# A change to a kernel

A Trainium2 kernel in Tile. Each change is traced through the code before it is run; then its result is given, and at the end why.

## The inputs

From the reference program:

~~~python
D_MODEL = 1024
BATCH = 1
SEQ = 512
DEPTH = 2
GRID_W = 64
CTX_LEN = 256
D_MIX = D_MODEL
BRANCH_W = D_MIX // 2
A_HEADS = 8
A_QK = BRANCH_W // (2 * A_HEADS)
A_V = 2 * A_QK
CONV_W = 3
C_HEADS = 8
C_HEAD_DIM = BRANCH_W // C_HEADS
NA_KH = 8
NA_KW = 16
D_GROUPS = 8
D_GROUP_W = BRANCH_W // D_GROUPS
Q_BLOCK = 128
ROPE_BASE = 10000.0
EPS = 1e-6
N_EVEN = (DEPTH + 1) // 2
N_ODD = DEPTH // 2
EVEN_IN = 8 * BRANCH_W
ODD_IN = 6 * BRANCH_W
DEPTH_2 = 1
SSD_HEADS = 8
SSD_HEAD_DIM = 64
SSD_D = SSD_HEADS * SSD_HEAD_DIM
SSD_GROUPS = 2
SSD_STATE = 128
SSD_CONV = 4
SSD_CHUNK = 128
SSD_CONV_DIM = SSD_D + 2 * SSD_GROUPS * SSD_STATE
SSD_COLS = SSD_D + SSD_CONV_DIM + SSD_HEADS
RWKV_HEADS = 8
RWKV_HEAD_DIM = 64
RWKV_D = RWKV_HEADS * RWKV_HEAD_DIM
DECAY_LORA = 64
AAA_LORA = 64
GATE_LORA = 128
RWKV_COLS = 3 * RWKV_D + DECAY_LORA + AAA_LORA + GATE_LORA
RWKV_GN_EPS = 64e-5
D_MIX_2 = SSD_D + RWKV_D
D_IN = SSD_COLS + RWKV_COLS
D_FF = 2816
FFN_CONV = 3
NORM_EPS = 1e-6
def setup_inputs(seed=0):
    out = dict(first_inputs(seed))
    for name, value in second_inputs(seed + 1).items():
        if name != "x":
            out[name + "_2"] = value
    return out
def setup_inputs(seed=0):
    import zlib
    import numpy as np
    out = dict(_drawn_inputs(seed))
    spreads = {}
    factors = {'lam_a': 8.0,
     'rpb_c': 6.343,
     'ssd_conv_b_2': 3.525,
     'ssd_d_2': 3.027,
     'rwkv_w2_2': 8.0,
     'rwkv_a0_2': 4.118,
     'rwkv_k_k_2': 3.667,
     'rwkv_k_a_2': 2.803,
     'rwkv_ln_w_2': 3.634,
     'rwkv_ln_b_2': 8.0,
     'ffn_conv_b_2': 3.793}
    for name, (base, spread) in spreads.items():
        noise = np.random.default_rng([zlib.crc32(name.encode()), seed]).standard_normal(out[name].shape)
        drawn = base * np.exp(spread * noise) if base else spread * noise
        out[name] = __import__('jax').numpy.asarray(drawn.astype(out[name].dtype))
    for name, factor in factors.items():
        out[name] = (out[name] * factor).astype(out[name].dtype)
    return out
~~~

## The kernel

This version passes the check below. Parts that the changes do not touch are left out, as marked.

~~~python
import math
import numpy as np
import concourse.bass as bass
import concourse.tile as tile
from concourse import mybir
F32 = mybir.dt.float32
F32R = mybir.dt.float32r
BF16 = mybir.dt.bfloat16
AF = mybir.ActivationFunctionType
ALU = mybir.AluOpType
AX = mybir.AxisListType
PSUM = bass.MemoryType.PSUM
P = 128
T = 512
L = 256
TA = T + L
EPS = 1e-6
PV = {}
_n = 0
for _name, _w in (
    ("npre0", 8), ("bmod0", 16), ("bmod1", 16), ("npre1", 8), ("pmix", 8), ("pffn", 8), ("subln", 1), ("conv", 12),
    ("scw", 32), ("scb", 8), ("snorm", 4), ("sd", 4), ("mu", 14), ("w0", 4), ("a0", 4),
# ... lines 23 to 26 left out
NPV = _n
def f32(ap):
    return ap.bitcast(F32)
def chain(gens):
    for g in gens:
        yield from g
def drain(g):
    for _ in g:
        pass
def mix(a, b):
    for t in a:
        yield t
        u = next(b, None)
        if u is not None:
            yield u
    yield from b
def weave(main, fill, all=True):
    left = 0.0
    for need in main:
        if callable(need):
            while not need():
                t = next(fill)
                left -= t[0] if isinstance(t, tuple) else t
            continue
        left += need
        while left > 0:
            t = next(fill, None)
            if t is None:
                left = 0.0
            else:
                left -= t[0] if isinstance(t, tuple) else t
    if all:
        drain(fill)
class Sched:
    def __init__(self):
        self.now = 0.0
    def until(self, t):
        return 0.0, max(0.0, t - self.now)
    def run(self, lanes, fill, ratio=0.0):
        owed, cur, ready, free = 0.0, None, {g: self.now for g in lanes}, self.now
        def step(g):
            t = next(g, None)
            if t is not None:
                pe, t = t if isinstance(t, tuple) else (0.0, t) if callable(t) else (t, 0.0)
                self.now += pe
                t = (pe, t if t is None or callable(t) else self.now + t)
            return t
        def can(r):
            return r() if callable(r) else r <= self.now
# ... lines 76 to 97 left out
class Part:
    def __init__(self, hi, lo, make=None):
        self.hl, self.make = (hi, lo), make
    def get(self):
        if self.make is not None:
            g, self.make = self.make, None
            drain(g)
        return self.hl
class Kern:
    q0, q1, q2, q3 = 4.2, 3.0, 0.8, 4.0
    l1, l2, lp, gs, gt, gz = 1.8, 0.6, 0.75, 0.9, 2.0, 2.0
    def __init__(self, tc, I, O, dbg):
        self.tc, self.nc, self.I, self.O, self.D = tc, tc.nc, I, O, dbg or {}
    def dbg(self, name, ap):
        if name in self.D:
            self.nc.sync.dma_start(self.D[name], ap)
    def wchunk(self, src, to=None):
        nc = self.nc
        raw = self.wp.tile([P, 1024], F32, name="wraw", bufs=2)
        nc.sync.dma_start(raw[:], src)
        hi, lo = to or (self.wp.tile([P, 1024], F32R, name="w" + s, bufs=2) for s in ("hi", "lo"))
        nc.scalar.copy(hi[:], raw[:])
        nc.vector.tensor_tensor(lo[:], raw[:], f32(hi[:]), op=ALU.subtract)
        return hi, lo
# ... lines 122 to 136 left out
    def part(self):
        return [self.ch.tile([P, 8, 256], F32R, name="ch", bufs=8) for _ in range(2)]
    def split(self, hi, lo, src):
        self.nc.scalar.copy(hi, src)
        self.nc.vector.tensor_tensor(lo, src, f32(hi), op=ALU.subtract)
    def setup(self, cp):
        nc, I = self.nc, self.I
        c = cp.tile([P, 8, 2], F32, name="c")
        nc.scalar.dma_start(c[:], I["cT"])
        self.pv = cp.tile([P, NPV], F32, name="pv")
        nc.scalar.dma_start(self.pv[:], I["pv"])
        self.idn = cp.tile([P, P], F32, name="idn")
        nc.scalar.dma_start(self.idn[:], I["idn"])
        self.sel = cp.tile([P, 2], F32, name="sel")
        nc.scalar.dma_start(self.sel[:], I["sel"])
        self.eps = cp.tile([P, 1], F32, name="eps")
        nc.vector.memset(self.eps[:], EPS)
        self.mhalf = cp.tile([P, 16], F32, name="mhalf")
        nc.vector.memset(self.mhalf[:], -0.5)
        self.bones = cp.tile([P, P], F32, name="bones")
# ... lines 157 to 159 left out
        one = cp.tile([P, 1], F32, name="one")
        nc.vector.memset(one[:], 1.0)
        self.ones = one[:].to_broadcast([P, P])
        th = cp.tile([P, 8, 2], F32, name="cth")
        nc.scalar.activation(th[:], c[:], AF.Tanh, scale=0.5)
        nc.vector.tensor_scalar(th[:], th[:], 0.5, 0.5, op0=ALU.mult, op1=ALU.add)
        self.sc = cp.tile([P, 8, 32], F32, name="silc")
        nc.vector.memset(self.sc[:], 0.0)
        nc.vector.tensor_tensor(self.sc[:, :, 0:2], th[:], c[:], op=ALU.mult)
    def pvc(self, name, j=0):
        o = PV[name] + j
        return self.pv[:, o:o + 1]
    def mod_row(self, l, g, bank, sp, raws, nraw):
        nc = self.nc
        row = sp("row")
        for m in range(2):
            acc = bank()
            for kk in range(2):
                raw = raws.tile([P, 1024], F32, name="wraw", bufs=nraw)
# ... lines 179 to 187 left out
    def rows(sp):
        return lambda name: sp.tile([P, 512], F32, name=name, bufs=2 if name == "gb" else 1)
    def mod_cols(self, l, vec, bank, sp, raws, nraw=2, halves=(0, 1)):
# ... lines 191 to 211 left out
    def gates(self, l, Gs, bank, sp, raws, nraw):
        nc = self.nc
        for h in range(2):
            for row in self.mod_row(l, 4 + h, bank, sp, raws, nraw):
                if isinstance(row, float):
                    yield row
            bm = sp("gb")
            nc.sync.dma_start(bm[:], self.I["bmod"][l:l + 1, 2048 + h * 512:2560 + h * 512].partition_broadcast(P))
            npo = sp("gb")
            nc.sync.dma_start(npo[:], self.I["npost"][l:l + 1, h * 512:(h + 1) * 512].partition_broadcast(P))
            for s, G in enumerate(Gs):
                pt = bank()
                nc.tensor.matmul(pt[:], self.sel[:, s:s + 1].to_broadcast([P, P]), row[:], start=True, stop=True)
                cs = slice(h * 512, (h + 1) * 512)
                nc.vector.tensor_tensor(G[:, cs], pt[:], bm[:], op=ALU.add)
                nc.vector.tensor_tensor(G[:, cs], G[:, cs], npo[:], op=ALU.mult)
                yield 0.9
    def rstd(self, sp, x, junk):
        nc = self.nc
        r = sp.tile([P, 1], F32, name="rstd", bufs=8)
        nc.scalar.activation(junk, x, AF.Square, scale=1.0 / 32, accum_out=r[:])
        nc.gpsimd.tensor_tensor(r[:], r[:], self.eps[:], op=ALU.add)
        nc.gpsimd.tensor_tensor(r[:], r[:], self.mhalf[:, 0:1], op=ALU.pow)
        return r
    def rsqrt_bc(self, sp, t, src, n, scale, add=None, least=None):
        nc = self.nc
        nc.vector.transpose(t[:, 0:n], src)
        r = sp.tile([P, 16], F32, name="rq", bufs=2)
        m = n // 32
        v = t[:, 0:n:32]
        if least is None:
            nc.vector.tensor_scalar(r[:, 0:m], v, scale, add, op0=ALU.mult, op1=ALU.add)
        else:
            nc.vector.tensor_scalar(r[:, 0:m], v, least, None, op0=ALU.max)
        nc.gpsimd.tensor_tensor(r[:, 0:m], r[:, 0:m], self.mhalf[:, 0:m], op=ALU.pow)
        nc.vector.transpose(t[:, 0:n].rearrange("p (m k) -> p m k", k=32), r[:, 0:m].unsqueeze(2).to_broadcast([P, m, 32]))
    def norm(self, x, y, sp):
        nc = self.nc
        r = self.rstd(sp, x, y)
        nc.scalar.activation(y, x, AF.Copy, scale=r[:])
    def norm_T(self, xs, tmp, bank, hl, scale, bias, j2s=range(4)):
        nc = self.nc
        hi, lo = hl
        for j2 in j2s:
            pt = bank()
            if bias is not None:
                uu = tmp()
            for jj in range(2):
                for i in range(2):
                    j = j2 * 2 + jj
                    nc.tensor.transpose(pt[:, jj * 256 + i * P:jj * 256 + (i + 1) * P], xs[:, i, j * P:(j + 1) * P], self.idn[:])
            for jj in range(2):
                j = j2 * 2 + jj
                src = pt[:, jj * 256:(jj + 1) * 256]
                if bias is None:
                    nc.scalar.activation(hi[:, j, :], src, AF.Copy, scale=scale(j))
                    nc.vector.scalar_tensor_tensor(lo[:, j, :], src, scale(j), f32(hi[:, j, :]), op0=ALU.mult, op1=ALU.subtract)
                else:
                    u = uu[:, jj * 256:(jj + 1) * 256]
                    nc.scalar.activation(hi[:, j, :], src, AF.Identity, scale=scale(j), bias=bias(j))
                    if j % 4 == 3:
                        nc.scalar.activation(u, src, AF.Identity, scale=scale(j), bias=bias(j))
                    else:
                        nc.vector.tensor_scalar(u, src, scale(j), bias(j), op0=ALU.mult, op1=ALU.add)
                    (nc.vector if j % 4 == 1 else nc.gpsimd).tensor_tensor(lo[:, j, :], u, f32(hi[:, j, :]), op=ALU.subtract)
            yield 0.45
    def out_proj(self, src, ks, tiles, pos, lhs, sp, done, last=4, extra=None):
        mm = self.nc.tensor.matmul
        def step(n, k, w, i, po):
            a, b = lhs(i, k)
            for h in range(2):
                cs = slice(h * 512, (h + 1) * 512)
                mm(po[:, cs], a, w[0][:, cs], start=(n == 0), stop=False)
                mm(po[:, cs], a, w[1][:, cs], start=False, stop=False)
                mm(po[:, cs], b, w[0][:, cs], start=False, stop=(n == len(ks) - 1))
        m = len(ks) - last
        for n in range(m):
            w = self.wchunk(src[ks[n]])
            for i, po in zip(tiles, pos):
                step(n, ks[n], w, i, po)
            yield 1.3 * len(tiles)
        ws, run = [], []
        for k in ks[m:]:
            if sp is None:
                t = self.ch.tile([P, 2, 1024], F32R, name="ch", bufs=8)
            else:
                t = sp.tile([P, 2, 1024], F32R, name="wl", bufs=last)
            ws.append(self.wchunk(src[k], (t[:, 0], t[:, 1])))
        for i, po in zip(tiles, pos):
            for n in range(last):
                step(m + n, ks[m + n], ws[n], i, po)
                yield 1.3
                if n and extra is not None:
                    extra(i)
            run.append(done(i, po))
            next(run[-1])
            if len(run) > 1:
                drain(run[-2])
            next(run[-1])
        drain(run[-1])
    def resid(self, sp, po, G, x, out):
        nc = self.nc
        t = sp.tile([P, 1024], F32, name="rt", bufs=3)
        r = self.rstd(sp, po[:], t[:])
        yield
        nc.vector.scalar_tensor_tensor(t[:], po[:], r[:], G, op0=ALU.mult, op1=ALU.mult)
        nc.vector.tensor_tensor(out, t[:], x, op=ALU.add)
        yield
    def xs_tile(self):
        return self.ch.tile([P, 2, 1024], F32, name="ch", bufs=8)
    def next_part(self, xs, scale, bias):
        def make():
            part.hl = self.part()
            yield from self.norm_T(xs, self.tr[0], self.tr[1], part.hl, scale, bias)
        part = Part(None, None, make())
        return part
    def early(self, pp, sp, xn, when):
        t = []
        def bank():
            if not t:
                t.append(pp.tile([P, 1024], F32, name="po"))
            t.append(None)
            return t[0][:, len(t) % 2 * 512:len(t) % 2 * 512 + 512]
        def extra(i):
            if i in when:
                self.tr = (lambda: sp.tile([P, 1024], F32, name="rt", bufs=3), bank)
                for _ in range(2):
                    next(xn[when[i]].make, None)
        return extra
    def layer0(self):
        tc, nc, I = self.tc, self.nc, self.I
        mm = nc.tensor.matmul
        cp = self.cp
        V_, S_, G_ = nc.vector, nc.scalar, nc.gpsimd
        nlam = cp.tile([P, 1], F32, name="nlam")
        lam_init = 0.8 - 0.6 * math.exp(-0.3 * 0)
        sub = cp.tile([P, 1], F32, name="sub")
        V_.tensor_scalar(sub[:], self.pvc("subln"), (1.0 - lam_init) * 0.5, None, op0=ALU.mult)
        vec0 = cp.tile([P, 2, 16], F32, name="vec0")
        vec1 = cp.tile([P, 2, 16], F32, name="vec1")
        self.vec1 = vec1
        xn = [Part(*self.part()) for _ in range(3)]
        xa = self.ch.tile([P, 4, 1024], F32, name="m16", bufs=1)
        xb = self.ch.tile([P, 2, 1024], F32, name="m8", bufs=1)
        xs = (xa[:, 0:2], xa[:, 2:4], xb)
        def trans(p, tmp, bank, j2s):
            s = p // 2
            return self.norm_T(xs[p], tmp, bank, xn[p].hl, lambda j: vec0[:, 0, j * 2 + s:j * 2 + s + 1],
                               lambda j: vec0[:, 1, j * 2 + s:j * 2 + s + 1], j2s)
        with tc.tile_pool(name="n0", bufs=1) as sp, tc.tile_pool(name="n0p", bufs=6, space=PSUM, reuse_waits="tile") as ps:
            bank = lambda: ps.tile([P, 512], F32, name="mm")
            for i in range(6):
                x = sp.tile([P, 1024], F32, name="x", bufs=6)
                nc.sync.dma_start(x[:], I["x"][i * P:(i + 1) * P] if i < 4 else I["ctx"][(i - 4) * P:(i - 3) * P])
                self.norm(x[:], xs[i // 2][:, i % 2], sp)
            for hf in range(2):
                drain(self.mod_cols(0, vec0, bank, self.rows(sp), sp, 12, (hf,)))
                if hf == 0:
                    for p in range(3):
                        drain(trans(p, lambda: sp.tile([P, 512], F32, name="nu", bufs=3), bank, (0, 1)))
            lam = sp.tile([P, 4, 32], F32, name="lam")
            S_.dma_start(lam[:], I["lam"].partition_broadcast(P))
            lp = sp.tile([P, 2, 32], F32, name="lp")
            ls = sp.tile([P, 2], F32, name="ls")
# ... lines 376 to 381 left out
        ap_ = tc.alloc_tile_pool(name="att0", bufs=1, reuse_waits="tile")
        scp = tc.alloc_tile_pool(name="sc0", bufs=2, space=PSUM, reuse_waits="tile")
        mp = tc.alloc_tile_pool(name="mm0", bufs=2, space=PSUM, reuse_waits="tile")
        avp = tc.alloc_tile_pool(name="av0", bufs=1, space=PSUM, reuse_waits="tile")
        sbank = lambda: scp.tile([P, 1024], F32, name="s")
        for p in range(3):
            xn[p].make = trans(p, lambda: ap_.tile([P, TA], F32, name="p1", bufs=2), sbank, (2, 3))
        rope = ap_.tile([P, 2, T], F32, name="rope")
        S_.dma_start(rope[:], I["rope"])
        scale = 32 ** -0.5
        def t3(name, n=TA, dt=F32, bufs=1):
            return ap_.tile([P, n], dt, name=name, bufs=bufs)
        def proj(ch):
            px = mp.tile([P, 512], F32, name="mm")
            pc = mp.tile([P, 512], F32, name="mm")
            yield from self.dense((I["wie"][ch], [(px[:, 0:256], xn[0]), (px[:, 256:512], xn[1]), (pc[:, 0:L], xn[2])]))
            return px, pc[:, 0:L]
        def qkproj(ch, order):
# ... lines 400 to 415 left out
            for h in range(2):
                s = ap_.tile([P, 2, TA], F32R, name="st" + order, bufs=4)
# ... lines 418 to 424 left out
        def gate(ch, g):
            px, pc = yield from proj(ch)
            S_.activation(g[:, 0:T], px[:], AF.Tanh, scale=0.5)
            S_.activation(g[:, T:], pc, AF.Tanh, scale=0.5)
            V_.scalar_tensor_tensor(g[:, 0:T], g[:, 0:T], 1.0, px[:], op0=ALU.add, op1=ALU.mult)
            V_.scalar_tensor_tensor(g[:, T:], g[:, T:], 1.0, pc, op0=ALU.add, op1=ALU.mult)
        units = {}
        now = []
        def att_proj(j):
            yield lambda: j < 2 or j - 1 in now
            Q = yield from qkproj(4 * j, "hhll")
            K = yield from qkproj(4 * j + 1, "hlhl")
# ... lines 437 to 440 left out
            vg = self.ch.tile([P, 2, 1024], F32, name="ch", bufs=8)
            V = vg[:, 0, 0:TA].rearrange("p (i c) -> p i c", c=P)
            g = vg[:, 1, 0:TA]
            yield from gate(4 * j + 3, g)
            for i0, n in ((0, 4), (4, 2)):
                pt = mp.tile([P, 512], F32, name="mm")
# ... lines 447 to 451 left out
        def scores(j, part, qi, h):
            Q, K = units[j][0:2]
            qt, w = (qi, TA) if part == 0 else (4 + qi, L)
            nm = ap_.tile([P, 2], F32, name="nm", bufs=4)
            sm = ap_.tile([P, 2], F32, name="sm", bufs=4)
            p = []
            for m in range(2):
# ... lines 459 to 466 left out
                pm = ap_.tile([P, TA], F32, name="p%d" % m, bufs=1 + m)
# ... lines 468 to 474 left out
        def transposes(pp, at, i0, n, eng):
            pt = avp.tile([P, 512], F32, name="tr")
            for i in range(n):
                nc.tensor.transpose(pt[:, i * P:(i + 1) * P], pp[:, (i0 + i) * P:(i0 + i + 1) * P], self.idn[:])
            eng(at[:, i0:i0 + n, :], pt[:, 0:n * P])
        def av(j, part, qi, AT, ov):
            V = units[j][2]
            n, k0 = (6, 0) if part == 0 else (2, 4)
            for i in range(n):
                for h in range(2):
                    mm(ov[h * 64:(h + 1) * 64, qi * P:(qi + 1) * P], V[:, k0 + i, h * 64:(h + 1) * 64],
                       AT[h][:, i, :], start=(i == 0), stop=(i == n - 1))
        def post(j, part, ov):
            g = units[j][3]
            c0, n = (0, T) if part == 0 else (T, L)
            sq = t3("sq", T)
            S_.activation(sq[:, 0:n], ov[:, 0:n], AF.Square)
            yield
            pm = avp.tile([P, 512], F32, name="tr")
            mm(pm[:, 0:n], self.bones[:], sq[:, 0:n], start=True, stop=True)
            self.rsqrt_bc(ap_, sq, pm[:, 0:n], n, 1.0 / 64, add=EPS)
            V_.scalar_tensor_tensor(sq[:, 0:n], ov[:, 0:n], sub[:], sq[:, 0:n], op0=ALU.mult, op1=ALU.mult)
            G_.tensor_tensor(mx[:, j, :] if part == 0 else mc[:, j, :], sq[:, 0:n], g[:, c0:c0 + n], op=ALU.mult)
        def att():
# ... lines 499 to 501 left out
            def ahead(n):
                nonlocal nxt, t
                if n < len(steps):
                    st = steps[n]
                    if st[1:] == (0, 0, 0):
                        yield lambda: st[0] in units
                        now.append(st[0])
                    nxt = scores(*st)
                    yield 0.22 if st[1] else 0.64
                    t = clk.now + (self.q1 if st[1] else self.q0)
            yield from ahead(0)
            for n, (j, part, qi, h) in enumerate(steps):
                yield clk.until(t)
                p = nxt
                at = ap_.tile([P, 6, P], F32, name="at", bufs=2)
# ... lines 517 to 520 left out
                for f in late:
                    yield clk.until(f[1])
                    next(f[0], None)
                late = []
                if part == 0:
# ... lines 526 to 530 left out
                if h:
                    yield clk.until(t0)
                    if qi == 0:
                        ov = avp.tile([P, 512], F32, name="av")
# ... lines 535 to 537 left out
                    if qi == 3 - 2 * part:
                        f = post(j, part, ov)
                        next(f)
                        late.append((f, clk.now + 1.2))
            for f in late:
                yield clk.until(f[1])
                next(f[0], None)
        def conv(j):
            px, pc = yield from proj(16 + 4 * j)
# ... lines 547 to 569 left out
        clk = Sched()
        drain(att_proj(0))
        mx = self.ch.tile([P, 8, T], F32, name="m16", bufs=1)
        mc = self.ch.tile([P, 8, L], F32, name="m8", bufs=1)
        mod = self.mod_cols(1, vec1, sbank, self.rows(ap_), self.wp)
        fill = [att_proj(1), conv(0), att_proj(2), conv(1), att_proj(3)]
        clk.run([att()], chain(fill + [mix(chain([conv(2), conv(3)]), mod)]))
        self.dbg("mx0", mx[:])
        self.dbg("mc0", mc[:])
# ... lines 579 to 581 left out
    def out0(self, mx, mc):
        tc, nc, I = self.tc, self.nc, self.I
        vec1 = self.vec1
        with tc.tile_pool(name="o0", bufs=1, reuse_waits="tile") as sp:
            Gs = [sp.tile([P, 1024], F32, name="G%d" % s) for s in range(2)]
            ks = (0, 1, 2, 4, 5, 6, 7, 3)
            mh = [None] * 3
            for p in (2, 0, 1):
                mh[p] = self.part()
                for j in ks:
                    self.split(mh[p][0][:, j], mh[p][1][:, j], mx[:, j, p * 256:(p + 1) * 256] if p < 2 else mc[:, j])
            x1 = self.ch.tile([P, 4, 1024], F32, name="m16", bufs=1)
            xn = [None] * 3
            xs = [None] * 3
            def lhs(i, k):
                return [t[:, k, (i % 2) * P:(i % 2 + 1) * P] for t in mh[i // 2]]
            def done(i, po):
                p, s = i // 2, 0 if i < 4 else 1
                x = sp.tile([P, 1024], F32, name="xr", bufs=3)
                nc.sync.dma_start(x[:], I["x"][i * P:(i + 1) * P] if i < 4 else I["ctx"][(i - 4) * P:(i - 3) * P])
                o = x1[:, i] if i < 4 else x[:]
                yield from self.resid(sp, po, Gs[s][:], x[:], o)
                if xs[p] is None:
                    xs[p] = self.xs_tile() if p < 2 else self.ch.tile([P, 2, 1024], F32, name="m8", bufs=1)
                self.norm(o, xs[p][:, i % 2], sp)
                if i % 2:
                    xn[p] = self.next_part(xs[p], lambda j: vec1[:, 0, j * 2 + s:j * 2 + s + 1],
                                           lambda j: vec1[:, 1, j * 2 + s:j * 2 + s + 1])
            with tc.tile_pool(name="o0q", bufs=4, space=PSUM, reuse_waits="tile") as ps, \
                    tc.tile_pool(name="o0p", bufs=2, space=PSUM, reuse_waits="tile") as pp:
                pos = [pp.tile([P, 1024], F32, name="po") for _ in range(2)]
                weave(self.out_proj(I["wout"][0], ks, (4, 5), pos, lhs, sp, done), self.gates(0, Gs, lambda: ps.tile([P, 512], F32, name="mm"), self.rows(sp), sp, 5))
            with tc.tile_pool(name="o0r", bufs=4, space=PSUM, reuse_waits="tile") as pp:
                pos = [pp.tile([P, 1024], F32, name="po") for _ in range(4)]
                drain(self.out_proj(I["wout"][0], ks, range(4), pos, lhs, sp, done, extra=self.early(pp, sp, xn, {2: 2, 3: 0})))
            self.dbg("x1", x1[:])
        return x1, xn
    WS = (0, 64, 192, 256)
    def layer1(self, xn, mx):
        tc, nc, I = self.tc, self.nc, self.I
        mm = nc.tensor.matmul
        V_, S_, G_ = nc.vector, nc.scalar, nc.gpsimd
        sp = tc.alloc_tile_pool(name="att1", bufs=1, reuse_waits="tile")
        scp = tc.alloc_tile_pool(name="sc1", bufs=3, space=PSUM, reuse_waits="tile")
        mp = tc.alloc_tile_pool(name="mm1", bufs=3, space=PSUM, reuse_waits="tile")
        avp = tc.alloc_tile_pool(name="av1", bufs=1, space=PSUM, reuse_waits="tile")
        cd = sp.tile([P, 256], F32, name="cd")
        nc.sync.dma_start(cd[:], I["dftd"])
        def t3(name, n=TA, dt=F32, bufs=1):
            return sp.tile([P, n], dt, name=name, bufs=bufs)
        def job(ch, ctx):
            px = mp.tile([P, 512], F32, name="mm")
            outs = [(px[:, 0:256], xn[0]), (px[:, 256:512], xn[1])]
            pc = None
            if ctx:
                pc = mp.tile([P, 512], F32, name="mm")
                outs = [(pc[:, 0:L], xn[2])] + outs
            return (I["wio"][ch], outs), (px, pc)
        ahead = {}
        def proj(ch, ctx):
            if ch in ahead:
                return ahead[ch]
            jb, res = job(ch, ctx)
            yield from self.dense(jb)
            return res
        def colmaj(ap):
            return ap.rearrange("p (c r) -> p r c", r=8)
        def rowmaj(ap):
            return ap.rearrange("p (r c) -> p r c", c=64)
        def gate(ch, name):
            px, _ = yield from proj(ch, False)
            g = t3(name, T, bufs=2)
            S_.activation(g[:], px[:], AF.Tanh, scale=0.5)
            V_.scalar_tensor_tensor(g[:], g[:], 1.0, px[:], op0=ALU.add, op1=ALU.mult)
            return g
        units = {}
        now = []
        def att_proj(j):
# ... lines 660 to 664 left out
            Q = [sp.tile([P, T], F32R, name="qs", bufs=4) for _ in range(2)]
# ... lines 666 to 675 left out
            K = []
            for h in range(2):
                hs = slice(h * 64, (h + 1) * 64)
                for src in (kh, kl):
                    k = sp.tile([P, TA], F32R, name="ks", bufs=8)
# ... lines 681 to 688 left out
            V = sp.tile([P, 9, P], F32, name="V", bufs=2)
            starts = [64 * i for i in range(7)] + [T, T + P]
            for i0 in (0, 4, 8):
                n = min(4, 9 - i0)
                pt = avp.tile([P, 512], F32, name="tr")
# ... lines 694 to 699 left out
        bias = self.ch.tile([P, 4, 2, 256], F32, name="m8", bufs=1)
        def load_bias(n):
            if n < 16:
                nc.sync.dma_start(bias[:, n % 4], I["rpb"][n // 4][:, n % 4 * 2:n % 4 * 2 + 2])
        def scores(j, qt, h):
            Q, K = units[j][0:2]
            ws = self.WS[qt]
            s = scp.tile([P, 512], F32, name="s")
# ... lines 708 to 712 left out
            nm = sp.tile([P, 2], F32, name="nm", bufs=4)
            V_.tensor_reduce(nm[:, 0:1], s[:], axis=AX.X, op=ALU.max, negate=True)
            p = sp.tile([P, T], F32, name="p", bufs=2)
# ... lines 716 to 719 left out
        def transposes(p, h):
            pt = avp.tile([P, 512], F32, name="tr")
            for i in range(4):
                nc.tensor.transpose(pt[:, i * P:(i + 1) * P], p[:, i * P:(i + 1) * P], self.idn[:])
            at = sp.tile([P, 4, P], F32, name="at", bufs=2)
            (S_.copy if h == 0 else V_.tensor_copy)(at[:], pt[:])
            return at
        def av(j, qt, AT, ov):
            V = units[j][2]
            ws = self.WS[qt]
            vi = (ws // 64, ws // 64 + 2, 7, 8)
            for i in range(4):
                for h in range(2):
                    mm(ov[h * 64:(h + 1) * 64, qt * P:(qt + 1) * P], V[:, vi[i], h * 64:(h + 1) * 64],
                       AT[h][:, i, :], start=(i == 0), stop=(i == 3))
        def att():
            steps = [(j, qt, h) for j in range(4) for qt in range(4) for h in range(2)]
            ats, ov, nxt, t = [], None, None, 0.0
            def ahead(n):
                nonlocal nxt, t
                if n < len(steps):
                    st = steps[n]
                    if st[1:] == (0, 0):
                        yield lambda: st[0] in units
                        now.append(st[0])
                    if st[2]:
                        load_bias(n // 2 + 3)
                    nxt = scores(*st)
                    yield 0.43
                    t = clk.now + self.q3
# ... lines 750 to 752 left out
            for n, (j, qt, h) in enumerate(steps):
# ... lines 754 to 758 left out
                if h:
                    yield clk.until(t0)
                    if qt == 0:
                        ov = avp.tile([P, 512], F32, name="av")
# ... lines 763 to 768 left out
        def fourier(j):
# ... lines 770 to 773 left out
            pq = sp.tile([P, 4, 256], F32, name="pq", bufs=1)
            for t2 in range(2):
                pt = mp.tile([P, 512], F32, name="mm")
# ... lines 777 to 781 left out
            y = mp.tile([P, 512], F32, name="mm")
# ... lines 783 to 788 left out
        self.tr = (lambda: t3("p", T, bufs=2), lambda: scp.tile([P, 512], F32, name="s"))
        jobs = [job(c, True) for c in (1, 2)]
        for ch, (_, r) in zip((1, 2), jobs):
            ahead[ch] = r
        drain(self.dense(*[jb for jb, _ in jobs]))
        cn = self.ch.tile([P, 4, T], F32, name="ch", bufs=8)
        sn = self.ch.tile([P, 4, T], F32, name="ch", bufs=8)
        nc.sync.dma_start(cn[:], I["dftn"][0])
        nc.sync.dma_start(sn[:], I["dftn"][1])
        drain(att_proj(0))
        G = []
        def gate1():
            g, r = (self.ch.tile([P, 4, 512], F32, name="ch", bufs=8) for _ in range(2))
            G.append(g[:, 0:2].rearrange("p a c -> p (a c)"))
            n = [0, 1, 2, 0, 1, 2]
            yield from self.gates(1, G, lambda: mp.tile([P, 512], F32, name="mm"),
                                  lambda name: r[:, 3 if name == "row" else n.pop()], self.wp, 2)
        fill = [att_proj(1), fourier(0), att_proj(2), fourier(1), att_proj(3), fourier(2)]
        clk.run([att()], chain(fill + [mix(fourier(3), gate1())]))
        self.dbg("mx1", mx[:])
        for p in (avp, mp, scp, sp):
            p.release()
        return G[0]
    def out_stage(self, tag, xin, xout, mx, lhs, wsrc, G, scale):
        tc, nc = self.tc, self.nc
        with tc.tile_pool(name="o" + tag, bufs=1, reuse_waits="tile") as sp:
            if callable(G):
                Gt = sp.tile([P, 1024], F32, name="G")[:]
                G(Gt)
            else:
                Gt = sp.tile([P, 1024], F32, name="G")[:]
                nc.scalar.copy(Gt, G)
            ks = (0, 1, 2, 4, 5, 6, 7, 3)
            if mx is not None:
                mh = [self.part() for _ in range(2)]
                for p in range(2):
                    for j in ks:
                        self.split(mh[p][0][:, j], mh[p][1][:, j], mx[:, j, p * 256:(p + 1) * 256])
                lhs = lambda i, k: [t[:, k, (i % 2) * P:(i % 2 + 1) * P] for t in mh[i // 2]]
            xn, xs = [], [None] * 2
            def done(i, po):
                p = i // 2
                o = xout(i, sp)
                yield from self.resid(sp, po, Gt, xin(i, sp), o)
                if xs[p] is None:
                    xs[p] = self.xs_tile()
                self.norm(o, xs[p][:, i % 2], sp)
                if i % 2:
                    xn.append(self.next_part(xs[p], scale, None))
                if self.spill is not None:
                    nc.sync.dma_start(self.spill[i * P:(i + 1) * P, :], o)
            with tc.tile_pool(name="p" + tag, bufs=4, space=PSUM, reuse_waits="tile") as pp:
                pos = [pp.tile([P, 1024], F32, name="po") for _ in range(4)]
                drain(self.out_proj(wsrc, ks, range(4), pos, lhs, sp, done, extra=self.early(pp, sp, xn, {3: 0})))
        return xn
    def mixer2(self, xn):
        tc, nc, I = self.tc, self.nc, self.I
        mm = nc.tensor.matmul
        V_, S_, G_ = nc.vector, nc.scalar, nc.gpsimd
        ch = self.ch
        sp = tc.alloc_tile_pool(name="m2", bufs=1, reuse_waits="tile")
        mp = tc.alloc_tile_pool(name="m2m", bufs=2, space=PSUM, reuse_waits="tile")
        wps = tc.alloc_tile_pool(name="m2w", bufs=4, space=PSUM, reuse_waits="tile")
        nps = tc.alloc_tile_pool(name="m2n", bufs=2, space=PSUM, reuse_waits="tile")
        def bank():
            return wps.tile([P, 512], F32, name="w")
        def b8():
            return sp.tile([P, 4, T], F32, name="b8", bufs=4)
        def c8(dt=F32):
            return ch.tile([P, 4, T], dt, name="ch", bufs=8)
        def as_t(ap):
            return ap.rearrange("p (t c) -> p t c", c=P)
        def hij(ap):
            return ap.rearrange("p (h i k) -> p h i k", h=2, k=64)
        def ihk(ap):
            return ap.rearrange("p (i h k) -> p h i k", h=2, k=64)
        def tp(out, src, n=P):
            nc.tensor.transpose(out, src, self.idn[0:n, 0:n])
        def load(name, shape):
            t = sp.tile(list(shape), F32, name="c_" + name)
            nc.sync.dma_start(t[:], I[name])
            return t
        def job(c):
            px = mp.tile([P, 512], F32, name="mm")
            return (I["wi2"][c], [(px[:, 0:256], xn[0]), (px[:, 256:512], xn[1])]), px
        ahead = {}
        def proj(c):
            if c in ahead:
                return ahead[c]
            jb, px = job(c)
            yield from self.dense(jb)
            return px
        def vec(name, n, src, a, b=None):
            t = sp.tile([P, n], F32, name=name)
            o = PV[src]
            V_.tensor_scalar(t[:], self.pv[:, o:o + n], a, b, op0=ALU.mult, op1=ALU.add if b is not None else ALU.bypass)
            return t
        wl = load("lora", (P, T))
        u3 = load("u3", (P, 384))
        tmask = load("tmask", (P, 32))
        first = load("first", (P, 1))
        cum = load("cum", (P, P))
        mk = load("mk", (P, P))
# ... lines 892 to 897 left out
        dtb = sp.tile([P, 2, 8], F32, name="dtb")
        nc.sync.dma_start(dtb[:], I["dtb"].partition_broadcast(P))
        negA = sp.tile([P, 8], F32, name="negA")
        S_.activation(negA[:], dtb[:, 1], AF.Exp)
        V_.tensor_scalar(negA[:], negA[:], -1.0, None, op0=ALU.mult)
        glo = sp.tile([P, T], F32, name="glo")
        ePC = sp.tile([P, 4, 8], F32, name="ePC")
        AR = sp.tile([P, 4, 4, 2, P], F32, name="AR")
        lw, bv, zg = b8(), b8(), b8()
        bt, kt, Bh, Kh = c8(), c8(), c8(), c8()
        AW = ch.tile([P, 8, 4, P], F32, name="m16", bufs=1)
        Vt = ch.tile([P, 4, T], F32, name="m8", bufs=1)
        MT = Bh[:].rearrange("p j (c k) -> p j c k", k=64)
        N = Kh[:].rearrange("p j (c k) -> p j c k", k=64)
        H = Vt
        Sf = AW[:].rearrange("p (j b) i c -> p j (b i c)", b=2)[:, :, 0:512]
        S = Sf.rearrange("p j (c k) -> p j c k", k=64)
        sx = tc.alloc_tile_pool(name="m2x", bufs=1, reuse_waits="tile")
        sab = tc.alloc_tile_pool(name="m2ab", bufs=1, reuse_waits="tile")
        AC = sab.tile([P, 32, 32], F32, name="AC")
        AC2 = sab.tile([P, 32, 32], F32, name="AC2")
        spa = tc.alloc_tile_pool(name="m2a", bufs=1, reuse_waits="tile")
        def shifted(c, out):
            px = yield from proj(c)
            S_.activation(out, px[:], AF.Copy, scale=omu[:, c:c + 1])
            V_.scalar_tensor_tensor(out[:, 1:T], px[:, 0:T - 1], self.pvc("mu", c), out[:, 1:T], op0=ALU.mult, op1=ALU.add)
        rkv_ = {}
        def rkv(j):
            t = spa.tile([P, 3, T], F32, name="rkv", bufs=2)
            rkv_[j] = t
            for i in range(3):
                yield from shifted(2 + 3 * j + i, t[:, i])
        w0b = sx.tile([P, T], F32, name="en")
        nc.sync.dma_start(w0b[:], I["w0"].partition_broadcast(P))
        lo = sab.tile([P, T], F32, name="lo")
        self.tr = (spa, bank)
        jobs = [job(c) for c in range(2)]
        for c in range(2):
            ahead[c] = jobs[c][1]
        drain(self.dense(*[jb for jb, _ in jobs]))
        drain(shifted(0, lo[:]))
        S_.activation(lo[0:64, :], lo[0:64, :], AF.Tanh)
        def glod():
            yield from shifted(1, glo[:])
            S_.activation(glo[:], glo[:], AF.Tanh, scale=0.5)
            V_.tensor_scalar(glo[:], glo[:], 0.5, 0.5, op0=ALU.mult, op1=ALU.add)
        def decay():
            yield 2.6
            for tt in range(4):
                pw = bank()
                mm(pw[:], lo[0:64, tt * P:(tt + 1) * P], wl[0:64, :], start=True, stop=True)
                V_.tensor_tensor(lw[:, tt], pw[:], w0b[:], op=ALU.add)
                S_.activation(lw[:, tt], lw[:, tt], AF.Tanh, scale=0.5)
                c = -0.5 * math.exp(-0.5)
                V_.tensor_scalar(lw[:, tt], lw[:, tt], c, c, op0=ALU.mult, op1=ALU.add)
                yield 1.0
        def tok(src, out):
            pt = bank()
            for i in range(4):
                tp(pt[:, i * P:(i + 1) * P], src[:, i * P:(i + 1) * P])
            out(pt)
        def e1(j):
            rm, km, vm = (rkv_[j][:, i] for i in range(3))
            ec = spa.tile([P, 4, 3, P], F32, name="ec")
            e0, e_1, e2 = (ec[:, :, i, :] for i in range(3))
            en, sq, kk, th = (sx.tile([P, T], F32, name=n) for n in ("en", "sq", "kk", "th"))
# ... lines 964 to 1016 left out
            def ab(hh, v):
                u4 = slice(j * 8 + hh, j * 8 + 8, 2)
                S_.copy(AC[:, u4, :], v[:, :, 0:32])
                V_.tensor_copy(AC2[:, u4, :], v[:, :, 32:64])
                for q in (1, 3):
                    qs = slice(q * 32, (q + 1) * 32)
                    S_.copy(AC[qs, u4, :], v[qs, :, 32:64])
# ... lines 1024 to 1029 left out
            ak = sx.tile([P, 2, 4, 64], F32, name="kk")
# ... lines 1031 to 1044 left out
        def zd(c):
            px = yield from proj(14 + c)
            S_.activation(zg[:, c], px[:], AF.Tanh, scale=0.5)
            V_.scalar_tensor_tensor(zg[:, c], zg[:, c], 1.0, px[:], op0=ALU.add, op1=ALU.mult)
        class Z:
            pass
        def xbc(c):
            px = yield from proj(18 + c)
            w = lambda d: hcw[:, c * 4 + 3 - d:c * 4 + 4 - d]
            y = sx.tile([P, T], F32, name=("en", "sq")[c % 2])
            th = sx.tile([P, T], F32, name=("kk", "th")[c % 2])
# ... lines 1056 to 1065 left out
        def dtd():
            px = yield from proj(26)
            sm = sp.tile([P, 384], F32, name="c_u3")
# ... lines 1069 to 1071 left out
            dr = sx.tile([P, T], F32, name="sq")
            S_.copy(dr[0:32, :], px[0:32, :])
            pt = mp.tile([P, 512], F32, name="mm")
            for i in range(4):
                tp(pt[:, i * 32:(i + 1) * 32], dr[0:32, i * P:(i + 1) * P], 32)
            def bc4(ap):
                return ap.unsqueeze(1).to_broadcast([P, 4, 8])
# ... lines 1079 to 1092 left out
        def dtsum():
            at, acs, tot, dec, dt = Z.at, Z.acs, Z.tot, Z.dec, Z.dt
            pt = mp.tile([P, 512], F32, name="mm")
# ... lines 1096 to 1105 left out
        def ssd_prep():
# ... lines 1107 to 1109 left out
            Bt, st_ = ([sx.tile([P, T], F32, name=n) for n in ns] for ns in (("en", "sq"), ("kk", "th")))
# ... lines 1111 to 1113 left out
            for c in range(4):
                pt = mp.tile([P, 512], F32, name="mm")
# ... lines 1116 to 1119 left out
            for g in range(2):
                pt = mp.tile([P, 512], F32, name="mm")
# ... lines 1122 to 1125 left out
                pt = mp.tile([P, 512], F32, name="mm")
# ... lines 1127 to 1131 left out
            for c in range(3):
                xd = spc.tile([P, T], F32, name="xd", bufs=2)
                G_.tensor_tensor(xd[:].rearrange("p (h k) -> p h k", k=64), X4[c],
                                 dec[:, c].unsqueeze(2).to_broadcast([P, 8, 64]), op=ALU.mult)
                pt = mp.tile([P, 512], F32, name="mm")
# ... lines 1137 to 1141 left out
                else:
                    t = spc.tile([P, T], F32, name="xd", bufs=2)
# ... lines 1144 to 1149 left out
        def ssd_front(h):
            bc, at, acs = Z.bc, Z.at, Z.acs
            pa = mp.tile([P, 512], F32, name="mm")
            for c in range(4):
                mm(pa[:, c * P:(c + 1) * P], at[:, c, h:h + 1].to_broadcast([P, P]), cum[:], start=True, stop=True)
            ea = spc.tile([P, T], F32, name="ea", bufs=4)
            S_.activation(ea[:], pa[:], AF.Exp)
            D = spc.tile([P, T], F32, name="D", bufs=4)
# ... lines 1158 to 1164 left out
        def ssd_heads():
# ... lines 1166 to 1168 left out
            for j in range(4):
# ... lines 1170 to 1175 left out
                py = nps.tile([P, 512], F32, name="n")
# ... lines 1177 to 1190 left out
        def ssd_norm(j):
            xs = Z.xs
            pm = nps.tile([P, 512], F32, name="n")
            for jj in (j - 1, j):
                q = spc.tile([P, T], F32, name="xd", bufs=2)
# ... lines 1196 to 1198 left out
            q = spc.tile([P, T], F32, name="xd", bufs=2)
# ... lines 1200 to 1206 left out
        def inverse():
            nonlocal wps, nps, spc, xt, g2, cen
            spa.release()
            spb = tc.alloc_tile_pool(name="m2b", bufs=1, reuse_waits="tile")
            X = spb.tile([P, 32, 32], F32, name="X")
            V_.transpose(X[:], AC[:].rearrange("p u t -> p t u"))
            R = spb.tile([P, 32, 32], F32, name="R")
            V_.tensor_copy(R[:], X[:])
            V_.memset(R[:].rearrange("p t s -> p (t s)")[:, 0:1024:33], 1.0)
            tmp = spb.tile([P, 240], F32, name="tmp")
# ... lines 1217 to 1223 left out
            TT = sab.tile([P, 32, 32], F32, name="AC")
            V_.transpose(TT[:], R[:])
            TN = spb.tile([P, 32, 32], F32, name="X")
            V_.transpose(TN[:], R[:].rearrange("p t s -> p s t"))
            Zt = spb.tile([P, 32, 32], F32, name="R")
            xt = AR[:].rearrange("p j i b c -> p (j i) b c")[:, :, 0, :].rearrange("p g (h k) -> p g h k", k=64)
            def ghk(ap):
                return ap.rearrange("p (g h) k -> p g h k", h=2)
# ... lines 1232 to 1260 left out
            wps = tc.alloc_tile_pool(name="m2v", bufs=5, space=PSUM, reuse_waits="tile")
            nps = tc.alloc_tile_pool(name="m2n2", bufs=1, space=PSUM, reuse_waits="tile")
            spc = tc.alloc_tile_pool(name="m2c", bufs=1, reuse_waits="tile")
            g2 = spc.tile([P, T], F32, name="g2")
            nc.sync.dma_start(g2[:], I["g2"])
            cen = spc.tile([P, P], F32, name="cen")
            V_.scalar_tensor_tensor(cen[:], self.bones[:], -1.0 / 64, self.idn[:], op0=ALU.mult, op1=ALU.add)
        spc = xt = g2 = cen = None
        def bank2():
            return wps.tile([P, 512], F32, name="v")
        past, out = [], []
        def flush():
            if len(past) == 4:
                if not rhl:
                    rhl.extend((c8(F32R), c8(F32R)))
                while out:
                    j = out.pop(0)
                    self.split(rhl[0][:, j], rhl[1][:, j], H[:, j])
        def pair(j):
# ... lines 1280 to 1291 left out
            dg = spc.tile([P, T], F32, name="dg").rearrange("p (c k) -> p c k", k=64)
# ... lines 1293 to 1311 left out
            def first(rs, i, hh, hs):
                h = 2 * j + hh
                B, K, V = (as_t(t[:, j])[rs, i, hs] for t in (Bh, Kh, Vt))
                return (AW[rs, h, i, 0:64], B), (B, AW[rs, h, i, 64:128]), (K, V)
            def second(rs, i, hh, hs):
                h = 2 * j + hh
                b, k = rb[rs, hh, i, :], rk[rs, hh, i, :]
                return (AW[rs, h, i, 0:64], b), (AW[rs, h, i, 64:128], b), (as_t(Vt[:, j])[rs, i, hs], k)
# ... lines 1320 to 1371 left out
        for p in (spc, sx, nps, wps, mp, sp):
            p.release()
        def lhs(i, k):
            return [t[:, k % 4, i * P:(i + 1) * P] for t in (shl if k < 4 else rhl)]
        return lhs
    def ffn(self, xn, x3):
        tc, nc, I = self.tc, self.nc, self.I
        V_, S_, G_ = nc.vector, nc.scalar, nc.gpsimd
        with tc.tile_pool(name="ffn", bufs=1, reuse_waits="tile") as sp:
            fs = []
            for i in range(6):
                if i < 2:
                    fs.append([self.ch.tile([P, 4, T], F32R, name="ch", bufs=8) for _ in range(2)])
                else:
                    n = 4 if i < 5 else 2
                    fs.append([sp.tile([P, n, T], F32R, name="f%d%s" % (i, s)) for s in "hl"])
            hw = sp.tile([P, 176], F32, name="hw")
            V_.tensor_scalar(hw[:], self.pv[:, PV["fcw"]:PV["fcw"] + 176], 0.5, None, op0=ALU.mult)
            with tc.tile_pool(name="ftr", bufs=2, space=PSUM, reuse_waits="tile") as trp, \
                    tc.tile_pool(name="fup", bufs=4, space=PSUM, reuse_waits="tile") as mp:
                self.tr = (sp, lambda: trp.tile([P, 512], F32, name="tr"))
                def job(c):
                    px = mp.tile([P, 512], F32, name="mm")
                    return (I["wup"][c], [(px[:, 0:256], xn[0]), (px[:, 256:512], xn[1])]), px
                for j in range(22):
# ... lines 1397 to 1400 left out
                    for s in range(2):
# ... lines 1402 to 1407 left out
                        y = sp.tile([P, T], F32, name="u%d" % s, bufs=2)
# ... lines 1409 to 1414 left out
                    th = sp.tile([P, T], F32, name="th", bufs=2)
# ... lines 1416 to 1420 left out
            with tc.tile_pool(name="fdn", bufs=4, space=PSUM, reuse_waits="tile") as pp:
                G = sp.tile([P, 1024], F32, name="G")
                nc.sync.dma_start(G[:], I["npost2"][1:2].partition_broadcast(P))
                pos = [pp.tile([P, 1024], F32, name="po") for _ in range(4)]
                def lhs(i, k):
                    return [t[:, k % 4, i * P:(i + 1) * P] for t in fs[k // 4]]
                def done(i, po):
                    yield from self.resid(sp, po, G[:], x3[:, i], x3[:, i])
                    nc.sync.dma_start(self.O["out"][i * P:(i + 1) * P, :], x3[:, i])
                drain(self.out_proj(I["wdn"], range(22), range(4), pos, lhs, None, done))
def build(tc, I, O, dbg=None, upto=99):
    k = Kern(tc, I, O, dbg)
    with tc.tile_pool(name="const", bufs=1) as k.cp, tc.tile_pool(name="wp", bufs=1) as k.wp, \
            tc.tile_pool(name="ch", bufs=1) as k.ch, \
            tc.tile_pool(name="dr", bufs=1, space=bass.MemoryType.DRAM) as dp, \
            tc.manual_schedule(engines={mybir.EngineType.PE}):
        k.setup(k.cp)
        spill = dp.tile([T, 1024], F32, name="x2")
        k.spill = None
        if upto <= 2 or "only2" not in k.D:
# ... lines 1441 to 1446 left out
            with tc.tile_pool(name="mx1", bufs=1, reuse_waits="tile") as mp:
                mx1 = mp.tile([P, 8, T], F32, name="mx1")
# ... lines 1449 to 1456 left out
        else:
            with tc.tile_pool(name="tst", bufs=1) as tp, tc.tile_pool(name="tsp", bufs=2, space=PSUM) as ps:
                xn2 = []
                for p in range(2):
                    xs = k.xs_tile()
                    for i in range(2):
                        x = tp.tile([P, 1024], F32, name="tx", bufs=2)
# ... lines 1464 to 1472 left out
        x3 = k.ch.tile([P, 4, 1024], F32, name="m16", bufs=1)
        def x2(i, sp):
            t = sp.tile([P, 1024], F32, name="xr", bufs=4)
            tc.nc.sync.dma_start(t[:], spill[i * P:(i + 1) * P, :])
            return t[:]
# ... lines 1478 to 1481 left out
def _cols(w, order):
    K = w.shape[0]
    out = np.empty((len(order), P, K), np.float32)
    for i, ix in enumerate(order):
        out[i] = w[:, ix].reshape(K // P, P, P).transpose(1, 0, 2).reshape(P, K)
    return out
def layout(inp):
# ... lines 1489 to 1512 left out
    pos = np.where((i < 16)[:, None], (t // 64)[None], (t % 64)[None]).astype(np.float64)
    ang = pos * inv[:, None]
    sgn = np.where((i % 16) < 8, -1.0, 1.0)[:, None]
    d["rope"] = np.tile(np.stack([np.cos(ang), np.sin(ang) * sgn], 1), (4, 1, 1)).astype(np.float32)
# ... lines 1517 to 1580 left out
    def put(name, a):
        a = np.asarray(a, np.float32)
        pv[:, PV[name]:PV[name] + a.shape[1]] = a
# ... lines 1584 to 1590 left out
    put("subln", np.tile(g["subln_a"][0], 2)[:, None])
# ... lines 1592 to 1611 left out
def kernel(**inputs):
    import concourse.bacc as bacc
    from concourse.bass_utils import run_bass_kernel_spmd
    arrays = layout(inputs)
    nc = bacc.Bacc("TRN2", target_bir_lowering=False, num_devices=1)
    I = {n: nc.dram_tensor("in_" + n, a.shape, F32, kind="ExternalInput").ap() for n, a in arrays.items()}
    O = {"out": nc.dram_tensor("out_0", (T, 1024), F32, kind="ExternalOutput").ap()}
    with tile.TileContext(nc, schedule_with_timeline_sim=True) as tc:
        build(tc, I, O)
    r = run_bass_kernel_spmd(nc, [{"in_" + n: a for n, a in arrays.items()}], core_ids=[0])
    return r.results[0]["out_0"].reshape(1, T, 1024)
~~~

## The check

Each version is built for the chip and then run in the instruction-level simulator with its race detector on. The run must end, and the outputs must be finite and agree with the reference within bounds. A version can fail by a data race, a semaphore race, a deadlock, NaN or inf, wrong values, a read of memory that it has not written, or a refusal by the build. The simulator fills memory that was never written with NaN and refuses most reads of bytes that still belong to an earlier tile. Tile gives a tile its slot at its first write; tiles of one tag take their slots in the order in which the code first writes them, while other ready work may be reordered; a deadlock over slots is found when the kernel is built.

## Change 1, to the kernel above

~~~diff
--- before.py
+++ after.py
@@ -301,12 +301,12 @@
             for n in range(last):
                 step(m + n, ks[m + n], ws[n], i, po)
                 yield 1.3
-                if n and extra is not None:
-                    extra(i)
+                if extra is not None:
+                    extra(i, n)
+            if run:
+                drain(run[-1])
             run.append(done(i, po))
             next(run[-1])
-            if len(run) > 1:
-                drain(run[-2])
             next(run[-1])
         drain(run[-1])
     def resid(self, sp, po, G, x, out):
@@ -325,18 +325,21 @@
             yield from self.norm_T(xs, self.tr[0], self.tr[1], part.hl, scale, bias)
         part = Part(None, None, make())
         return part
-    def early(self, pp, sp, xn, when):
+    def early(self, pp, sp, xn, parts, first):
         t = []
         def bank():
             if not t:
                 t.append(pp.tile([P, 1024], F32, name="po"))
             t.append(None)
             return t[0][:, len(t) % 2 * 512:len(t) % 2 * 512 + 512]
-        def extra(i):
-            if i in when:
+        def steps():
+            for p in parts:
                 self.tr = (lambda: sp.tile([P, 1024], F32, name="rt", bufs=3), bank)
-                for _ in range(2):
-                    next(xn[when[i]].make, None)
+                yield from xn[p].make
+        run = steps()
+        def extra(i, n):
+            if (i, n) >= first:
+                next(run, None)
         return extra
     def layer0(self):
         tc, nc, I = self.tc, self.nc, self.I
@@ -613,7 +616,7 @@
                 weave(self.out_proj(I["wout"][0], ks, (4, 5), pos, lhs, sp, done), self.gates(0, Gs, lambda: ps.tile([P, 512], F32, name="mm"), self.rows(sp), sp, 5))
             with tc.tile_pool(name="o0r", bufs=4, space=PSUM, reuse_waits="tile") as pp:
                 pos = [pp.tile([P, 1024], F32, name="po") for _ in range(4)]
-                drain(self.out_proj(I["wout"][0], ks, range(4), pos, lhs, sp, done, extra=self.early(pp, sp, xn, {2: 2, 3: 0})))
+                drain(self.out_proj(I["wout"][0], ks, range(4), pos, lhs, sp, done, extra=self.early(pp, sp, xn, (2, 0), (2, 0))))
             self.dbg("x1", x1[:])
         return x1, xn
     WS = (0, 64, 192, 256)
@@ -839,7 +842,7 @@
                     nc.sync.dma_start(self.spill[i * P:(i + 1) * P, :], o)
             with tc.tile_pool(name="p" + tag, bufs=4, space=PSUM, reuse_waits="tile") as pp:
                 pos = [pp.tile([P, 1024], F32, name="po") for _ in range(4)]
-                drain(self.out_proj(wsrc, ks, range(4), pos, lhs, sp, done, extra=self.early(pp, sp, xn, {3: 0})))
+                drain(self.out_proj(wsrc, ks, range(4), pos, lhs, sp, done, extra=self.early(pp, sp, xn, (0,), (3, 1))))
         return xn
     def mixer2(self, xn):
         tc, nc, I = self.tc, self.nc, self.I
~~~

### Trace

1. The diff, in its order.
- `out_proj`: the hook becomes `extra(i, n)` and is called for every n, 0 included. The drain of the previous `done` moves ahead of creating the new one. It touches the order of work on `po`, `rt`, `xr`, `xs`.
- `early`: `when` becomes `parts, first`. A generator `steps()` does `yield from xn[p].make` for each p. Each hook call advances it once. It touches the fifth `po` tile, tag `rt`, and the `ch` tiles of `part()`.
- `out0`: the arguments become `(2, 0), (2, 0)`.
- `out_stage`: the arguments become `(0,), (3, 1)`.

2. The moved drain, first trips. After the matmuls of i=0, `run` is empty, `done(0)` is created, and two `next` calls trace `rstd(po)`, then the `scalar_tensor_tensor` and the add. After i=1, `drain(run[-1])` completes `done(0)`: it makes `xs[0]` and norms row 0. Then two steps of `done(1)` follow. After i=2, `done(1)` completes, which builds `xn[0]` in both stages. After i=3, `done(2)` completes, `done(3)` takes two steps, and the last `drain(run[-1])` finishes it. Does any `done` stay unfinished? Each index 0 to 3 is drained once, so none. For the pair (4, 5), tile 4 is drained before `done(5)` is created, and tile 5 by the final drain. This closes.

3. Does `steps()` ever reach a part that does not exist yet? In `out0`, `xn[2]` comes from the earlier pass over tiles (4, 5), which ended with its own drain. `xn[0]` is wanted after the first part runs out.
   - Calls (2,0), (2,1), (2,2), (2,3) produce j2 = 0, 1, 2, 3 of `xn[2]`.
   - Call (3,0) resumes past the fourth yield, `yield from` ends, p becomes 0, and j2 = 0 of `xn[0]` is traced.
   
   `done(1)` was drained after i=2, so `xn[0]` exists by (3,0). In `out_stage`, (3,1) is later still, so `xn` has its element 0. No index error.

4. PSUM slots in `o0r`: 4 `po` tiles of [128, 1024] fp32 take 4 KiB, or 2 banks, each, 8 banks in all. The fifth tile, made in `bank()`, needs one of them back. At (2,0), have the reads of `pos[0]` been traced? Yes: `next(run[-1])` twice after i=0 traced both the Square pass and the `scalar_tensor_tensor`, and neither depends on a later TensorE instruction. With TensorE in manual program order, the transpose waits for its slot until the ScalarE and VectorE work on tile 0 is done. Halves: the first call leaves `len(t)` = 2, giving columns 0:512; the second leaves 3, giving 512:1024; they alternate, one bank each. Reusing a half is ordered by the tile dependencies. No cycle.

5. Tag `rt`, 3 slots, in `out0`. First writes run t(0), t(1), then uu for j2=0 at (2,0). The next uu, at (2,1), needs t(0), whose last reader is the add inside `resid`, traced after i=0. The uu of (2,2) needs t(1), whose last reader was traced after i=1. The reads of a uu, the GpSimd or VectorE subtract, are traced in the same trip. This closes.

6. Tag `ch`, 8 slots, in `out0`. Six tiles hold `mh`. `mh[2]` is finished with the (4, 5) pass. At (2,0) the live tiles are `mh[0]`, `mh[1]` (4), `xs[0]` (1) and `xn[2].hl` (2), which is 7. At (3,0) `mh[0]` is free after the i=1 matmuls, so `mh[1]` (2), `xs[0]`, `xn[2].hl` (2) and `xn[0].hl` (2) make 7, and `xs[1]` makes 8 after i=3. In `out_stage`, with `mh` of 4: 4, then 5 with `xs[0]`; at (3,1) `mh[0]` is free, giving 2 + 1 + 2 = 5, then `xs[1]`. No slot deadlock shows.

7. How many chunks does each part get through the hook? `norm_T` yields once per j2, and `next_part` leaves `j2s=range(4)`, so four advances trace all of a part.
   - `out0`, `xn[0]`: calls (3,0), (3,1), (3,2), (3,3) give j2 = 0 to 3. All four are traced before the fourth yield.
   - `out_stage`, `xn[0]`: `(i, n) >= (3, 1)` admits (3,1), (3,2), (3,3), and `last=4` stops n at 3. That gives three advances, j2 = 0, 1, 2. Chunk j2 = 3, with j = 6 and 7, is not traced here.
   
   The former code made two `next` calls at each of three n, six in all, enough for four.

8. Is j2 = 3 finished later by `Part.get`? It takes `g, self.make = self.make, None` and drains g. That works if the generator is still suspended. Who holds it? `part.make` does, but so does `run`, suspended inside `yield from xn[p].make`. `run` is referenced only by the closure `extra`, which is held only by the `out_proj` generator. `drain(self.out_proj(...))` ends and both are dropped. `self.tr` keeps `bank`, which closes over `t` and `pp`, not `run`. `steps` does not refer to `run` either, so there is no cycle to delay it.

9. What does dropping `run` do? A suspended Python generator is closed when its last reference goes. A close on one suspended in `yield from` is passed to the inner generator by its `close()`. So `xn[0].make` is closed, and through its own `yield from self.norm_T(...)` so is `norm_T`, at the yield after j2 = 2. The former code called `next(xn[...].make, None)` directly and no outer generator existed, so nothing closed it.
   
   Later, `get` sees `make is not None`, drains a closed generator, gets nothing, and returns `hl`. No error is raised.

10. The same close in `out0`: `xn[0].make` is stopped after its j2 = 3, with nothing left, and `xn[2].make` ran to its end. Harmless there. `xn[1]` is never handed to `steps` and stays open for `get`.

11. Who reads the missing bytes? In `mixer2`, `job` gives `(px[:, 0:256], xn[0])` to `self.dense`. `dense` is left out, but the contraction spans D_MODEL = 1024 = 8 chunks of 128, matching `hl` tiles of [P, 8, 256], so chunks 6 and 7 of both hi and lo are operands. The only writers are the `nc.scalar.activation(hi[:, j, :]...)` and `scalar_tensor_tensor(lo[:, j, :]...)` lines of `norm_T` at j2 = 3, which are never traced. That is 2 × 256 × 4 = 2048 bytes per partition in each of hi and lo. These `ch` slots held `mh` or other earlier tiles, so the bytes still belong to an earlier tile. The matmul read is refused rather than returning stale numbers.

12. Operand legality: no new instruction form, only moved transposes and copies. Nothing is added there.

13. Weighing. The moved drain, the fifth `po` slot, `rt` and `ch` all close. The fault in `out_stage` is certain on every schedule: three advances for four chunks, then a close that cuts off the fourth. It leaves nothing for the build's slot logic to trip on, so it is met at the first read of chunk 6 of `xn[0]` in the stage after the first `out_stage`. Forecast: a read of bytes the current tile never wrote.

Verdict before the run: it reads memory that it has not written, or goes out of bounds (chance of passing: 4 in 100).

### Result

The version read memory that it had not written, or went out of bounds.

~~~text
RuntimeError: Attempt to read data for sbuf tensor ch_8911 (id: 907) accessed memory that's potentially conflicting with
  - ch_6111 (line 797, 
~~~

## Trying a fix

Steps 7, 9 and 11 found it: ch_8911 is likely an `xn[0]` half without chunk 3. Line 797, in the failing version, creates `cn`, so ch_6111 owned those bytes; the message is cut there. The hook must advance four times; `(3, 0)` supplies that while the PSUM pool lives.

~~~diff
--- before.py
+++ after.py
@@ -843,5 +843,5 @@
             with tc.tile_pool(name="p" + tag, bufs=4, space=PSUM, reuse_waits="tile") as pp:
                 pos = [pp.tile([P, 1024], F32, name="po") for _ in range(4)]
-                drain(self.out_proj(wsrc, ks, range(4), pos, lhs, sp, done, extra=self.early(pp, sp, xn, (0,), (3, 1))))
+                drain(self.out_proj(wsrc, ks, range(4), pos, lhs, sp, done, extra=self.early(pp, sp, xn, (0,), (3, 0))))
         return xn
     def mixer2(self, xn):
~~~

Calls (3,0) to (3,3) now trace j2 = 0 to 3 before `run` is dropped, so the close cuts nothing off. `done(1)` is drained after the matmuls of i=2, so `xn[0]` exists at (3,0), and the reads of `pos[0]` are already traced. Even with four `ch` tiles of left operands live, `xs[0]`, two halves and `xs[1]` make eight. The hidden callers and a later fault remain the risk. Chance of passing: 90 in 100.

The patched version passed the check.

The run confirms that four advances cure the fault: chunk j2 = 3 of `xn[0]` is now written before `run` is dropped, though the patched version was not run on a chip. The patch gives up only the start at (3,1) instead of (3,0). `steps` still closes `make` when dropped early, so any later change to `first`, `parts` or `last` needs the count again. That j = 6 and 7 are read rests on the left-out `dense`.

## Why change 1 failed

The deciding rule is Python's generator close, a rule of the language: dropping the last reference to a suspended generator closes it, and a `yield from` passes the close inward. That it applies here is read from the code. The former `next(xn[when[i]].make, None)` had no outer generator to close. On a chip the matmul would use leftover data for two of eight chunks and give wrong numbers (not run).

The trace in hindsight. The forecast of the trace was right, and by the real cause. Step 7 decided it by counting; steps 8 and 9 showed why `Part.get` cannot finish the work. Recounted and correct: 2048 bytes in each of hi and lo, six calls in the former code, and four calls for `xn[0]` in `out0`.

Step 6 has a slip that changes nothing: it counts `mh[0]` as live at (2,0), but the last matmuls that read `mh[0]` are those of i=1, so its two tiles are free by then and five are live, not seven. By the same reading, the last reads of `mh[1]` and `xs[0]` are traced by the end of i=3, so five are live with `xs[1]`, not eight; where `out_stage` makes its own `mh`, three are live when `xs[0]` is made, not five. Steps 7, 8 and 9, which decide the case, hold.

Step 11 rests on the left-out `dense` for the read of all eight chunks, and step 9 rests on left-out lines for the call of `get`. It left the earlier owner open as "`mh` or other earlier tiles"; the message points to `cn` of `layer1`. The failing version reached simulation, so no slot deadlock was found in its build. The trace named no second fault, and the patched version passed without showing one.

To carry over. When a change wraps a lazily resumed generator in another through `yield from`, count the advances against its yields at every call site, and check who holds the wrapper, because dropping it suspended closes the inner one and a later drain silently does nothing.
